# A change to a kernel

A Trainium2 kernel in Tile for eight cores. Each change is traced through the code before it is run; then its result is given, and at the end why.

## The inputs

From the reference program:

~~~python
D_MODEL = 1024
BATCH = 1
SEQ = 512
DEPTH = 2
LRU_WIDTH = D_MODEL
LRU_BLOCKS = 8
LRU_BLOCK = LRU_WIDTH // LRU_BLOCKS
CONV_WIDTH = 4
LRU_C = 8.0
FOX_HEADS = 16
FOX_HEAD_DIM = D_MODEL // FOX_HEADS
FOX_WIDTH = FOX_HEADS * FOX_HEAD_DIM
FOX_BLOCK = 128
MLSTM_HEADS = 8
MLSTM_HEAD_DIM = D_MODEL // MLSTM_HEADS
MLSTM_WIDTH = MLSTM_HEADS * MLSTM_HEAD_DIM
MLSTM_CHUNK = 64
N_BRANCHES = 3
PEER_HEADS = 8
PEER_TOPK = 16
N_KEYS = 128
N_EXPERTS = N_KEYS * N_KEYS
PEER_QDIM = 256
PEER_HALF = PEER_QDIM // 2
PEER_BLOCK = 64
NORM_EPS = 1e-6
IN_SIZES = (LRU_WIDTH, 3 * FOX_WIDTH, FOX_HEADS, 3 * MLSTM_WIDTH, 2 * MLSTM_HEADS, MLSTM_WIDTH, N_BRANCHES * D_MODEL)
IN_COLS = LRU_WIDTH + 3 * FOX_WIDTH + FOX_HEADS + 3 * MLSTM_WIDTH + 2 * MLSTM_HEADS + MLSTM_WIDTH + N_BRANCHES * D_MODEL
kernel_name = 'hybrid_rglru_fox_mlstm_peer'
~~~

The reference program's inputs, by name, type and shape, before any split over the cores:

~~~text
x: bfloat16 [1, 512, 1024]
norm1_w: bfloat16 [2, 1024]
w_in: bfloat16 [2, 1024, 11296]
lru_conv_w: bfloat16 [2, 4, 1024]
lru_conv_b: bfloat16 [2, 1024]
lru_wa: bfloat16 [2, 8, 128, 128]
lru_ba: bfloat16 [2, 1024]
lru_wx: bfloat16 [2, 8, 128, 128]
lru_bx: bfloat16 [2, 1024]
lru_lambda: bfloat16 [2, 1024]
fox_fgate_b: bfloat16 [2, 16]
mlstm_igate_b: bfloat16 [2, 8]
mlstm_fgate_b: bfloat16 [2, 8]
mlstm_norm_w: bfloat16 [2, 1024]
merge_gate_b: bfloat16 [2, 3072]
w_br_lru: bfloat16 [2, 1024, 1024]
w_br_fox: bfloat16 [2, 1024, 1024]
w_br_mlstm: bfloat16 [2, 1024, 1024]
w_out: bfloat16 [2, 1024, 1024]
norm2_w: bfloat16 [2, 1024]
peer_wq: bfloat16 [2, 1024, 2048]
peer_subkeys1: bfloat16 [2, 128, 128]
peer_subkeys2: bfloat16 [2, 128, 128]
peer_u: bfloat16 [2, 16384, 1024]
peer_v: bfloat16 [2, 16384, 1024]
final_norm_w: bfloat16 [1024]
~~~

## The kernel

This version passes the check below. Parts that the changes do not touch are left out, as marked.

~~~python
from contextlib import ExitStack
import concourse.bass as bass
from concourse import mybir
from concourse.kernels.custom_comms.mesh import tile_mesh_allgather_device, tile_mesh_alltoall_device
BF = mybir.dt.bfloat16
F16 = mybir.dt.float16
F32 = mybir.dt.float32
U32 = mybir.dt.uint32
ALU = mybir.AluOpType
AF = mybir.ActivationFunctionType
AX = mybir.AxisListType
G8 = [list(range(8))]
# ... lines 13 to 31 left out
def kernel(tc, ins, outs):
    nc = tc.nc
    V, A, PE, GP, SP = nc.vector, nc.scalar, nc.tensor, nc.gpsimd, nc.sync
    pid = SP.partition_id()
    pidv = V.partition_id()
    NLE, EXPT, GELU = "natural_log_exp_and_others", "exp_and_others", "gelu_apprx_tanh_and_others"
    HF = [slice(0, 32), slice(32, 64)]
    with (
        tc.sbuf_pool(name="const", bufs=1) as cp,
# ... lines 41 to 46 stand in the diff
            return pp.tile([128, 512 if dt == F32 else 1024], dt, name=name, tag="mm")
        def sm_ps(name, dt=F32):
            return pp.tile([128, 512 if dt == F32 else 1024], dt, name=name, tag="sm")
        BUFS = {"E1": 3, "P": 2, "PT": 2, "Et": 2}
        def tl(name, shape, dt, tag):
            return ap_.tile(list(shape), dt, name=name, tag=tag, bufs=BUFS.get(tag, 1))
        def big(name, shape=(128, 8, 1024), dt=BF):
            return wp.tile(list(shape), dt, name=name, tag="big", bufs=5)
        def after(dma, inst):
            tc.add_manual_dep(dma.ins, inst.ins.name,
                              mybir.DependencyInfo(mybir.DependencyClass.Sync, mybir.DependencyReason.SCHED_ONLY),
                              reason="order")
# ... lines 59 to 64 left out
        for i in range(4):
            SP.dma_start(out=x_sb[:, i, :], in_=ins["x"][0, i * 128:(i + 1) * 128, :])
        xo = tl("xo", [64, 1024], BF, "Et")
        for h in range(2):
            SP.dma_start(out=xo[HF[h], :], in_=ins["x"][0, bass.ds(256 * h + pid * 32, 32), :])
        rows = cp.tile([128, 128], BF, name="rows")
        V.memset(rows[:], 0.0)
        SP.dma_start(out=rows[58:64, :],
                     in_=ins["merge_gate_b"].rearrange("l (b c) -> (l b) c", b=3)[:, bass.ds(pid * 128, 128)])
        SEG = dict(lru=0, fq=1024, fk=2048, fv=3072, mq=4112, mk=5136, mv=6160, mo=7200,
                   g0=8224, g1=9248, g2=10272)
        WO = {s: i * 128 for i, s in enumerate(("lru", "fq", "fk", "mq", "mk", "mo", "g0", "g1", "g2", "fv", "mv", "g"))}
        def load_win(l, split=False):
# ... lines 78 to 80 left out
            vv = wt[:, 8 * WO["fv"]:8 * WO["fv"] + 2048].rearrange("p (k c) -> p k c", k=8)
            v["v"] = vv
            v["fv"], v["mv"] = vv[:, :, 0:128], vv[:, :, 128:256]
            wax = wt[:, 8 * 1536:8 * 1536 + 256].rearrange("p (a c) -> p a c", a=2)
            wgl = cp.tile([128, 8, 32], BF, name=f"wgl{l}", tag="wgl")
            def ld(s):
                return SP.dma_start(out=v[s], in_=wl[:, :, bass.ds(SEG[s] + pid * 128, 128)])
            SP.dma_start(out=wgl[:, :, 0:16], in_=wl[:, :, 4096:4112])
            SP.dma_start(out=wgl[:, :, 16:32], in_=wl[:, :, 7184:7200])
            wg = v["g"]
            V.memset(wg, 0.0)
            for c, off in ((0, bass.ds(2 * pidv, 1)), (32, bass.ds(1 + 2 * pidv, 1)),
                           (64, bass.ds(24 + pidv, 1)), (96, bass.ds(16 + pidv, 1))):
                V.tensor_copy(wg[:, :, c:c + 1], wgl[:, :, off])
            ld("lru")
            ld("fq")
# ... lines 97 to 103 stand in the diff
                    if m is not None:
                        after(d, m)
            if split:
                rest(segs[:3])
                return v, lambda m: rest(segs[3:], m)
            rest(segs)
            return v
        w_cur = load_win(0)
        for q, (r, src) in enumerate((
# ... lines 113 to 118 left out
            (A if q % 2 == 0 else GP).dma_start(out=rows[r:r + src.shape[0], :], in_=src)
        gbb = cp.tile([128, 2], BF, name="gbb")
        V.memset(gbb[:], 0.0)
        for p, src in ((0, ins["fox_fgate_b"][:, 0:1]), (32, ins["fox_fgate_b"][:, 1:2]),
                       (64, ins["mlstm_fgate_b"][:, :]), (96, ins["mlstm_igate_b"][:, :])):
            GP.dma_start(out=gbb[p:p + 1, :], in_=src.rearrange("l o -> o l"))
        identh = cp.tile([128, 128], F16, name="identh")
        identb = cp.tile([128, 128], BF, name="identb")
        for t in (identh, identb):
            GP.memset(t[:], 0.0)
            GP.affine_select(t[:], t[:], pattern=[[-1, 128]], compare_op=ALU.not_equal,
                             fill=1.0, base=0, channel_multiplier=1)
        onesb = cp.tile([128, 128], BF, name="onesb")
        V.memset(onesb[:], 1.0)
        maskb = cp.tile([128, 128], F16, name="maskb")
        GP.memset(maskb[:], 0.0)
        GP.affine_select(maskb[:], maskb[:], pattern=[[-1, 128]], compare_op=ALU.is_ge,
                         fill=-60000.0, base=0, channel_multiplier=1)
        mask01 = cp.tile([128, 128], F16, name="mask01")
        GP.memset(mask01[:], 1.0)
        GP.affine_select(mask01[:], mask01[:], pattern=[[1, 128]], compare_op=ALU.is_ge,
                         fill=0.0, base=0, channel_multiplier=-1)
        iota = cp.tile([128, 128], F16, name="iota")
        GP.iota(iota[:], pattern=[[1, 128]], base=0, channel_multiplier=0,
                allow_small_or_imprecise_dtypes=True)
        sel = tl("sel", [128, 16, 8, 16], F16, "C4")
# ... lines 145 to 153 stand in the diff
        V.memset(self_[32:33, 1, :], -1.0)
        V.memset(self_[64:65, 2, :], -1.0)
        V.memset(self_[96:97, 2, :], 1.0)
        selcol = cp.tile([128, 2], F32, name="selcol")
        V.memset(selcol[:], 0.0)
        V.memset(selcol[64:65, 0:1], -1.0)
        V.memset(selcol[96:97, 0:1], 1.0)
        V.memset(selcol[64:65, 1:2], 1.0)
        one11 = cp.tile([128, 1], F32, name="one11")
        V.memset(one11[:], 1.0)
        epsc = cp.tile([128, 1], F32, name="epsc")
        V.memset(epsc[:], EPS)
        tiny = cp.tile([128, 1], F32, name="tiny")
        V.memset(tiny[:], 1e-37)
        ones256 = onesb[:, 0:1].broadcast_to([128, 256])
# ... lines 169 to 171 left out
        ssq = cp.tile([128, 12], F32, name="ssq")
# ... lines 173 to 179 left out
        def scale(i):
            A.activation(ssq[:, 4 + i:5 + i], ssq[:, i:i + 1], AF.Ln, bias=epsc[:], scale=1.0 / 1024)
            A.activation(ssq[:, 8 + i:9 + i], ssq[:, 4 + i:5 + i], AF.Exp, scale=-0.5)
# ... lines 183 to 185 left out
        scale(0)
        stat(2)
        stat(3)
        for i in range(1, 4):
            scale(i)
        cps = sm_ps("cps", BF)
        PE.transpose(cps[:, 0:128], rows[:], identb[:])
        cols = cp.tile([128, 128], F32, name="cols")
# ... lines 194 to 200 left out
        tps = [(mm_ps if k % 2 == 0 else sm_ps)("tp", F16) for k in range(8)]
        for i in range(4):
            for k in range(8):
                PE.transpose(tps[k][:, i * 128:(i + 1) * 128], xs[:, i, k * 128:(k + 1) * 128], identh[:])
        for k in range(8):
            if k % 2 == 0 or k == 7:
                V.tensor_scalar(xnT[:, k, :], tps[k][:, 0:512], n1(0)[:, k:k + 1], None, ALU.mult)
            else:
                A.activation(xnT[:, k, :], tps[k][:, 0:512], AF.Copy, scale=n1(0)[:, k:k + 1])
        gb = cp.tile([128, 2], F32, name="gb")
        A.copy(gb[:], gbb[:])
        half = cp.tile([128, 16], F32, name="half")
# ... lines 213 to 219 left out
        lamt = cp.tile([128, 12], F32, name="lamt")
        lam = cols[:, 54:56]
        A.activation(lamt[:, 0:2], lam, AF.Abs)
        A.activation(lamt[:, 2:4], lamt[:, 0:2], AF.Exp, scale=-1.0)
# ... lines 224 to 226 left out
        kk = cp.tile([128, 4], F32, name="kk")
        V.tensor_scalar(kk[:, 0:2], lamt[:, 8:10], 4.0, None, ALU.mult)
        V.tensor_scalar(kk[:, 2:4], lamt[:, 8:10], -4.0, None, ALU.mult)
        tsel = cp.tile([128, 16], F32, name="tsel")
        V.tensor_reduce(tsel[:], sel[:, :, :, 0], axis=AX.X, op=ALU.add)
        tselh = cp.tile([128, 16], F16, name="tselh")
        V.tensor_copy(tselh[:], tsel[:])
        hmask = cp.tile([128, 8], F32, name="hmask")
        V.tensor_reduce(hmask[:], sel[:, :, :, 0].rearrange("p t h -> p h t"), axis=AX.X, op=ALU.add)
        xT = cp.tile([128, 8, 64], F32, name="xT")
        def own_x():
            xop = sm_ps("xop", BF)
            for k in range(8):
                PE.transpose(xop[:, k * 64:(k + 1) * 64], xo[:, k * 128:(k + 1) * 128], identb[0:64, 0:64])
            V.tensor_copy(xT[:].rearrange("p k t -> p (k t)"), xop[:, 0:512])
        class Rms:
            def __init__(self, wcol, out, sl=slice(0, 64)):
                self.wcol, self.out, self.sl, self.n = wcol, out, sl, sl.stop - sl.start
            def pre(self, ks=slice(0, 8)):
# ... lines 246 to 250 left out
                V.tensor_tensor(self.xw[:, ks, 0:n], xT[:, ks, sl],
                                self.wcol[:, ks].unsqueeze(2).broadcast_to([128, ks.stop - ks.start, n]), ALU.mult)
            def mm(self):
                n = self.n
                ps = sm_ps("rms")
                for k in range(8):
                    PE.matmul(ps[:, 0:n], lhsT=onesb[:], rhs=self.sq[:, k, 0:n], start=(k == 0), stop=(k == 7))
                rs = tl("rs", [128, 2, 64], F32, "rs")
                A.activation(rs[:, 0, 0:n], ps[:, 0:n], AF.Ln, bias=epsc[:], scale=1.0 / 1024)
                A.activation(rs[:, 1, 0:n], rs[:, 0, 0:n], AF.Exp, scale=-0.5)
                V.tensor_tensor(self.out, self.xw[:, :, 0:n], rs[:, 1:2, 0:n].broadcast_to([128, 8, n]), ALU.mult)
        UT = wp.tile([128, 16, 8, 128], BF, name="UT")
        def load_u(l, i):
# ... lines 264 to 276 stand in the diff
                    (V.tensor_copy if i % 2 == 0 else A.copy)(UT[:, i].rearrange("p k e -> p (k e)"), utp[:])
                    self.i += 1
        class Mixer:
            def __init__(self, l, w, xnT):
                self.l, self.w, self.xnT = l, w, xnT
                self.first = None
                self.scr = big(f"scr{l}", (128, 4096), F32)
                self.grow = self.scr[:, 0:2048].rearrange("p (j t) -> p j t", j=4)
                self.gz = self.grow[:, 1, :]
                self.lr = self.grow
                self.negc = self.scr[:, 2048:3072].rearrange("p (j t) -> p j t", j=2)
                self.Mb = self.scr[:, 3072:3584]
                self.og = self.scr[:, 3584:4096]
                self.zp = tl("zp", [128, 515], F32, "zp")
                V.memset(self.zp[:, 0:3], 0.0)
                self.lrx = tl("lrx", [128, 512], F32, "lrx")
                self.fqT = tl("fqT", [128, 512], F16, "fqT")
                self.fkT = tl("fkT", [128, 512], F16, "fkT")
                self.mqT = tl("mqT", [128, 512], F16, "mqT")
                self.mkT = tl("mkT", [128, 512], F16, "mkT")
                self.vx = tl("vx", [128, 4, 257], F16, "vx")
                V.memset(self.vx[:, :, 256:257], 1.0)
                self.xc = tl("xc", [128, 512], F32, "xc")
                self.xch = tl("xch", [128, 512], F16, "E1")
                self.yb = tl("yb", [128, 4, 128], F16, "E1")
                self.snd = tl("snd", [128, 8, 6, 64], F16, "A8")
                self.fst = tl("fst", [128, 4, 3, 2], F32, "fst")
                self.ss = tl("ss", [128, 2, 512], F32, "D4")
                self.col = tl("col", [128, 4, 5], F32, "col")
                self.Em = tl("Em", [128, 1280], F16, "C4")
                self.mst = tl("mst", [128, 4, 12], F32, "mst")
                self.mh = None
                self.mr = tl("mr", [128, 8], F32, "mr")
                self.mhh = None
                self.P, self.PT, self.sp, self.rp = {}, {}, {}, {}
            def proj(self, seg, h):
                ps = mm_ps("proj")
                for k in range(8):
                    m = PE.matmul(ps[:, 0:256], lhsT=self.w[seg][:, k, :], rhs=self.xnT[:, k, 256 * h:256 * h + 256],
# ... lines 316 to 319 left out
            def hs(self, h):
                return slice(256 * h, 256 * h + 256)
# ... lines 322 to 325 left out
            def p_fq(self, h):
                A.activation(self.fqT[:, self.hs(h)], self.proj("fq", h), AF.Copy, scale=0.125)
            def p_fk(self, h):
                V.tensor_copy(self.fkT[:, self.hs(h)], self.proj("fk", h))
            def p_mq(self, h):
                A.activation(self.mqT[:, self.hs(h)], self.proj("mq", h), AF.Copy, scale=128.0 ** -0.5)
            def p_mk(self, h):
                V.tensor_copy(self.mkT[:, self.hs(h)], self.proj("mk", h))
            def p_v(self, i):
                vps = mm_ps("vps")
                for k in range(8):
                    PE.matmul(vps[:, 0:256], lhsT=self.xnT[:, k, i * 128:(i + 1) * 128], rhs=self.w["v"][:, k, :],
# ... lines 338 to 343 left out
            def p_gate(self, b, h):
                A.activation(self.slot(3 + b, h), self.tok(self.proj(f"g{b}", h)), AF.Identity, bias=hgb(self.l, b), scale=0.5)
            def p_og(self, h):
                og = self.og[:, self.hs(h)]
                A.activation(og, self.proj("mo", h), AF.Tanh, scale=0.5)
                V.tensor_scalar(og, og, 1.0, hnw(self.l), ALU.add, ALU.mult)
            def g_chain(self, h):
# ... lines 351 to 354 left out
                A.activation(t, t, AF.Exp, scale=-1.0)
                A.activation(t, t, AF.Ln, bias=one11[:])
                V.scalar_tensor_tensor(t, gz, 0.0, t, ALU.min, ALU.subtract)
# ... lines 358 to 361 left out
            def conv(self, h):
                l, zp, hs = self.l, self.zp, self.hs(h)
                xc = self.xc[:, hs]
                o = 256 * h
                V.tensor_scalar(xc, zp[:, 3 + o:259 + o], cw(l, 3), cvec(0, l), ALU.mult, ALU.add)
                for k in range(3):
                    V.scalar_tensor_tensor(xc, zp[:, k + o:k + o + 256], cw(l, k), xc, ALU.mult, ALU.add)
            def lru_gates(self, h):
                hs = self.hs(h)
                A.copy(self.xch[:, hs], self.xc[:, hs])
                rp = self.rp[h] = mm_ps("rp")
                PE.matmul(rp[:, 0:256], lhsT=self.w["wa"], rhs=self.xch[:, hs], start=True, stop=True)
                PE.matmul(rp[:, 256:512], lhsT=self.w["wx"], rhs=self.xch[:, hs], start=True, stop=True)
            def lru_act(self, h):
                l, hs, lr, rp = self.l, self.hs(h), self.lr, self.rp[h]
                t3, l0, l1, l2 = self.lrx[:, hs], lr[:, 0, hs], lr[:, 1, hs], lr[:, 2, hs]
                A.activation(l0, rp[:, 0:256], AF.Tanh, bias=hba(l), scale=0.5)
                A.activation(l1, rp[:, 256:512], AF.Tanh, bias=hbx(l), scale=0.5)
                A.activation(l2, l0, AF.Exp, bias=kk[:, 2 + l:3 + l], scale=kk[:, 2 + l:3 + l])
                A.activation(l0, l0, AF.Tanh, bias=kk[:, l:l + 1], scale=kk[:, l:l + 1])
                V.tensor_tensor(t3, l2, l2, ALU.mult)
                V.scalar_tensor_tensor(t3, t3, 1.0, l0, ALU.add, ALU.mult)
                V.scalar_tensor_tensor(l1, l1, 1.0, self.xc[:, hs], ALU.add, ALU.mult)
            def lru_end(self, h):
                hs, lr, t3 = self.hs(h), self.lr, self.lrx[:, self.hs(h)]
                A.activation(t3, t3, AF.Ln, bias=tiny[:])
                A.activation(t3, t3, AF.Exp, scale=0.5)
# ... lines 389 to 393 left out
            def m_eps(self, h):
                hs = self.hs(h)
                eps_ = sm_ps("eps_")
                PE.matmul(eps_[:, 0:256], lhsT=self_[:, 2, :], rhs=self.grow[:, 3, hs], start=True, stop=True)
                V.tensor_tensor_scan(self.Mb[:, hs], ones256, eps_[:, 0:256], 0.0 if h == 0 else self.Mb[:, 255:256],
                                     ALU.mult, ALU.max)
            def m_col(self, h):
                colp = sm_ps("colp")
                for jj in range(2):
                    j = 2 * h + jj
                    PE.matmul(colp[:, 4 * jj:4 * jj + 2], lhsT=self.grow[:, 3, j * 128:(j + 1) * 128], rhs=selcol[:],
                              start=True, stop=True)
                    PE.matmul(colp[:, 4 * jj + 2:4 * jj + 3], lhsT=self.Mb[0:1, j * 128:(j + 1) * 128], rhs=one11[0:1, :],
# ... lines 407 to 410 left out
                A.activation(c[:, :, 4], c[:, :, 3], AF.Exp, scale=-1.0)
            EB = {0: [(0, [(0, 0, 0), (1, 1, 256)], 384)],
                  1: [(384, [(0, 2, 0), (1, 2, 256)], 512), (896, [(2, 2, 0), (3, 3, 256)], 384)]}
            def epos(self, j, i):
                for base, blks, _ in self.EB[i // 2]:
# ... lines 416 to 418 left out
            def m_sp(self, h):
                for gi, (base, blks, n) in enumerate(self.EB[h]):
                    sp = self.sp[gi] = sm_ps("sp")
                    for j, q0, o in blks:
                        w = (2 * h + 2 - q0) * 128
                        PE.matmul(sp[:, o:o + w], lhsT=self.mkT[:, j * 128:(j + 1) * 128],
                                  rhs=self.mqT[:, q0 * 128:q0 * 128 + w], start=True, stop=True)
            def m_E(self, h):
                for gi, (base, blks, n) in enumerate(self.EB[h]):
                    Et = tl("Et", [128, 512], F32, "Et")
                    for j, q0, o in blks:
                        w = (2 * h + 2 - q0) * 128
                        A.activation(Et[:, o:o + w], self.Mb[:, q0 * 128:q0 * 128 + w], AF.Exp,
                                     bias=self.col[:, j, 0:1], scale=-1.0)
                    E = self.Em[:, base:base + n]
                    V.scalar_tensor_tensor(E, Et[:, 0:n], 1.0, self.sp[gi][:, 0:n], ALU.min, ALU.mult)
# ... lines 435 to 438 left out
            def m_nps(self, h):
# ... lines 440 to 442 left out
                nps = sm_ps("nps")
                for ii in range(2):
                    i = 2 * h + ii
                    for j in range(i + 1):
                        e = self.epos(j, i)
                        PE.matmul(nps[:, 129 * ii:129 * ii + 129], lhsT=self.Em[:, e:e + 128], rhs=self.vx[:, j, 128:257],
# ... lines 449 to 454 left out
                V.tensor_tensor(mh[:, 2 * h:2 * h + 2, :], n3[:, :, 0:128], m2[:, :, 1:2].broadcast_to([128, 2, 128]), ALU.mult)
# ... lines 456 to 458 left out
            def m_ln(self, h):
                mst, mh, mr = self.mst, self.mh, self.mr
                A.activation(mr[:, 2 * h:2 * h + 2], mst[:, 2 * h:2 * h + 2, 9], AF.Ln, bias=epsc[:])
                A.activation(mr[:, 4 + 2 * h:6 + 2 * h], mr[:, 2 * h:2 * h + 2], AF.Exp, scale=-0.5)
                if self.mhh is None:
                    self.mhh = tl("mhh", [128, 4, 128], F16, "mhh")
                for i in (2 * h, 2 * h + 1):
                    V.tensor_scalar(self.mhh[:, i, :], mh[:, i, :], mst[:, i, 8:9], mr[:, 4 + i:5 + i],
                                    ALU.subtract, ALU.mult)
            def m_out(self, h):
                mtp = sm_ps("mtp", F16)
                for i in range(2):
                    PE.transpose(mtp[:, i * 128:(i + 1) * 128], self.mhh[:, 2 * h + i, :], identh[:])
                V.tensor_tensor(self.slot(2, h), self.tok(mtp[:, 0:256]), self.tok(self.og[:, self.hs(h)]), ALU.mult)
            def f_negc(self, h):
                hs = self.hs(h)
                ncp = sm_ps("ncp")
                for x in range(2):
                    PE.matmul(ncp[:, 256 * x:256 * x + 256], lhsT=self_[:, x, :], rhs=self.grow[:, 3, hs], start=True, stop=True)
                A.copy(self.negc[:, :, hs], ncp[:].rearrange("p (x t) -> p x t", x=2))
            def f_S(self, qt):
                n = (qt + 1) * 128
                fst = self.fst[:, qt]
                for x in range(2):
                    S = mm_ps("S")
                    hp = slice(64 * x, 64 * x + 64)
                    PE.matmul(S[:, 0:n], lhsT=self.fqT[hp, qt * 128:n], rhs=self.fkT[hp, 0:n], start=True, stop=False)
                    PE.matmul(S[:, n - 128:n], lhsT=identh[:], rhs=maskb[:], start=False, stop=True)
# ... lines 487 to 489 left out
            def f_E(self, qt):
# ... lines 491 to 493 left out
                for x in range(2):
                    A.activation(P[:, x, 0:n], self.ss[:, x, 0:n], AF.Exp, bias=fst[:, 1, x:x + 1],
                                 accum_out=fst[:, 2, x:x + 1])
                V.reciprocal(fst[:, 0, :], fst[:, 2, :])
            def f_T(self, qt):
                n = (qt + 1) * 128
                ptp = sm_ps("ptp", F16)
                for x in range(2):
                    for j in range(qt + 1):
                        PE.transpose(ptp[:, x * n + j * 128:x * n + (j + 1) * 128], self.P[qt][:, x, j * 128:(j + 1) * 128],
# ... lines 504 to 506 left out
            def f_O(self, qt):
                n = (qt + 1) * 128
                op = sm_ps("op")
                for x in range(2):
                    for j in range(qt + 1):
                        PE.matmul(op[:, 64 * x:64 * x + 64], lhsT=self.PT[qt][:, x * n + j * 128:x * n + (j + 1) * 128],
                                  rhs=self.vx[:, j, 64 * x:64 * x + 64], start=(j == 0), stop=(j == qt))
                V.tensor_tensor(self.yb[:, qt, :].rearrange("p (x d) -> p x d", x=2),
                                op[:, 0:128].rearrange("p (x d) -> p x d", x=2),
                                self.fst[:, qt, 0, :].unsqueeze(2).broadcast_to([128, 2, 64]), ALU.mult)
            def f_Y(self, qt):
                ytp = sm_ps("ytp", F16)
                PE.transpose(ytp[:, 0:128], self.yb[:, qt, :], identh[:])
                r0 = 4 * (qt % 2)
                V.tensor_copy(self.snd[:, r0:r0 + 4, 1, HF[qt // 2]], ytp[:, 0:128].rearrange("p (r j) -> p r j", r=4))
            def whole(self, us):
                seq(self, us, "g0 lru0 g1 lru1")
                own_x()
                seq(self, us, """gch0 conv0 fq0 gch1 conv1 fk0 fix0 fix1 mq0 mk0 lrug0 v0 eps0 negc0 v1 lrug1
                    EXPT lact0 og0 S0 col0 lact1 og1 sp0 NLE E0 eps1 negc1 S1 mE0 fq1 T0 E1 lend0 fk1 mq1 nps0 O0 T1
                    lend1 mk1 Y0 col1 O1 ln0 v2 S2 sp1 Y1 v3 E2 mout0 lout0 S3 mE1 gate00 gate01 T2 E3 lout1
                    gate10 gate11 T3 nps1 O2 gate20 O3 Y2 ln1 gate21 u Y3 mout1""")
            def part1(self, us, hook1, hook2):
                seq(self, us, "g0 lru0 fq0")
                hook1()
                seq(self, us, "gch0 conv0 fk0 v0")
                hook2()
                seq(self, us, """fix0 v1 lrug0 mq0 eps0 negc0 EXPT lact0 og0 mk0 S0 col0 sp0 E0 gate00 S1 mE0 gate10 T0
                    E1 gate20 nps0""")
            def part2(self, us):
                seq(self, us, """g1 lru1 NLE gch1 O0 T1 fq1 conv1 fk1 fix1 lend0 Y0 mq1 O1 mk1 eps1 negc1 ln0 v2 lrug1 Y1
                    EXPT lact1 og1 NLE v3 mout0 lout0 S2 col1 sp1 u E2 S3 mE1 gate01 T2 E3 gate11 T3 lend1 nps1 O2
                    gate21 O3 Y2 ln1 lout1 u Y3 mout1""")
        def seq(m, us, text):
            names = dict(g=m.p_g, lru=m.p_lru, fq=m.p_fq, fk=m.p_fk, mq=m.p_mq, mk=m.p_mk, v=m.p_v, og=m.p_og,
                         gch=m.g_chain, fix=m.g_fix, conv=m.conv, lrug=m.lru_gates, lact=m.lru_act, lend=m.lru_end,
                         lout=m.lru_out, eps=m.m_eps, col=m.m_col, sp=m.m_sp, mE=m.m_E, nps=m.m_nps, ln=m.m_ln,
                         mout=m.m_out, negc=m.f_negc, S=m.f_S, E=m.f_E, T=m.f_T, O=m.f_O, Y=m.f_Y)
            for t in text.split():
                if t in ("EXPT", "NLE"):
                    preload(EXPT if t == "EXPT" else NLE)
                elif t == "u":
                    us.go(1)
                elif t.startswith("gate"):
                    m.p_gate(int(t[4]), int(t[5]))
                else:
                    names[t[:-1]](int(t[-1]))
# ... lines 554 to 566 stand in the diff
                vp = mm_ps("vp")
                for i in range(16):
                    m = PE.matmul(vp[:, 0:256], lhsT=self.vt[i // 8][:, i % 8, k * 128:(k + 1) * 128],
                              rhs=self.wrc[hh][:, :, i, :], start=(i == 0), stop=(i == 15))
                (V.tensor_copy if k % 2 == 0 else A.copy)(
                    self.ysn[:, :, k, :], vp[:, 0:256].rearrange("p (r t) -> p r t", r=8))
                return m
            def send(self):
# ... lines 575 to 577 left out
            def red(self, hh):
                yp = sm_ps("yp")
                for r in range(8):
                    PE.matmul(yp[:, 0:256], lhsT=identh[:], rhs=self.yrc[:, r].rearrange("p k t -> p (k t)"),
                              start=(r == 0), stop=(r == 7))
                V.tensor_tensor(xT[:, :, HF[hh]], xT[:, :, HF[hh]],
                                yp[:, 0:256].rearrange("p (k t) -> p k t", k=8), ALU.add)
        def final_half(hh, rms, fT):
            ob = tl("ob", [32, 1024], BF, "Et")
            fp = sm_ps("fp", BF)
            for k in range(8):
                PE.transpose(fp[0:32, k * 128:(k + 1) * 128], fT[:, k, :], identb[:])
            V.tensor_copy(ob[:, 0:512], fp[0:32, 0:512])
            A.copy(ob[:, 512:1024], fp[0:32, 512:1024])
            og_ = big(f"og{hh}", (32, 8, 1024))
            tile_mesh_allgather_device(tc, og_[:], ob[:], "R p f -> S p R f", replica_groups=G8)
            SP.dma_start(out=outs[0][0, 256 * hh:256 * hh + 256, :].rearrange("(r t) d -> t r d", r=8), in_=og_[:])
        def load_merge(l, dep):
            wbr = []
            for nme in ("w_br_lru", "w_br_fox", "w_br_mlstm", "w_out"):
                t = big(f"{nme}_{l}")
                for q in range(4):
                    d = SP.dma_start(out=t[:, 2 * q:2 * q + 2, :],
                                     in_=ins[nme][l].rearrange("(k p) c -> p k c", p=128)[:, 2 * q:2 * q + 2, :])
                    if dep is not None:
                        after(d, dep)
                wbr.append(t)
            return wbr[:3], wbr[3]
        def load_sub(l):
            t = tl("subn", [128, 2, 128], BF, "subn")
            SP.dma_start(out=t[:, 0, :], in_=ins["peer_subkeys1"][l])
# ... lines 609 to 615 stand in the diff
            if l == 0:
                wbr, wo = load_merge(0, None)
                subn = load_sub(0)
                for i in range(12):
                    load_u(0, i)
                mix.whole(us)
            else:
                subn = load_sub(1)
                mix.part2(us)
# ... lines 625 to 630 left out
            sbp = sm_ps("sbp", BF)
            for j in range(2):
                PE.transpose(sbp[:, j * 128:(j + 1) * 128], subn[:, j, :], identb[:])
            V.tensor_copy(subT[:].rearrange("p j n -> p (j n)"), sbp[:, 0:256])
            wq = [wp.tile([128, 8, 1024], BF, name=f"wq0_{l}", tag="win"), big(f"wq1_{l}")]
            us.go(8 if l == 0 else 8)
# ... lines 637 to 641 left out
            for b in range(3):
                mps = [mm_ps("mp")]
                mps.append(mm_ps("mp") if b == 2 else mps[0])
                for j in range(8):
                    for k in range(8):
                        mp = mps[j // 4]
                        m = PE.matmul(mp[:, j * 64:(j + 1) * 64], lhsT=wbr[b][:, k, j * 128:(j + 1) * 128],
                                      rhs=rcv[:, k, b, :], start=(k == 0), stop=(k == 7))
                        if b == 0 and j == 0 and k == 0:
                            for hf in range(2):
                                for q in range(4):
                                    after(SP.dma_start(out=wq[hf][:, 2 * q:2 * q + 2, :],
                                                       in_=ins["peer_wq"][l].rearrange("(k p) c -> p k c", p=128)[
                                                           :, 2 * q:2 * q + 2, hf * 1024:(hf + 1) * 1024]), m)
                        if k == 7 and j % 4 == 3 and b == 2:
                            js = slice(j - 3, j + 1)
# ... lines 658 to 666 left out
            us.go(1 if l == 0 else 2)
            hown = tl("hown", [128, 8, 64], F16, "hown")
            r2 = Rms(n2(l), hown[:])
            xps = [mm_ps("xp"), mm_ps("xp")]
            for jh in range(2):
                xp = xps[jh]
                ks = slice(4 * jh, 4 * jh + 4)
                for j in range(4):
                    for k in range(8):
                        PE.matmul(xp[:, j * 64:(j + 1) * 64], lhsT=wo[:, k, (4 * jh + j) * 128:(4 * jh + j + 1) * 128],
# ... lines 677 to 680 left out
            us.go(1)
            r2.mm()
            us.go(16)
# ... lines 684 to 687 left out
            qps = [sm_ps("qp"), sm_ps("qp")]
            for hw in range(2):
                for hf in range(2):
                    for h in range(4 * hw, 4 * hw + 4):
                        c = (h % 4) * 256 + hf * 128
                        for k in range(8):
                            PE.matmul(qps[hf][:, h * 64:(h + 1) * 64], lhsT=wq[hw][:, k, c:c + 128],
                                      rhs=hown[:, k, :], start=(k == 0), stop=(k == 7))
            sps = [sm_ps("s1p"), sm_ps("s2p")]
            for hf in range(2):
                (V.tensor_copy if hf == 0 else A.copy)(
                    qT[:, hf], qps[hf][:].rearrange("p (h t T) -> p T t h", h=8, T=4))
            for hf in range(2):
                for T in range(4):
                    PE.matmul(sps[hf][:, T * 128:(T + 1) * 128], lhsT=qT[:, hf, T].rearrange("p t h -> p (t h)"),
                              rhs=subT[:, hf, :], start=True, stop=True)
            vsrc = ins["peer_v"][l].rearrange("(i p) d -> p i d", p=128)
            act = big(f"act{l}", (128, 16, 512), F16)
            wrb = big(f"wr{l}", (128, 2, 8, 16, 32), F16)
            vt = [big(f"v{j}_{l}") for j in range(2)]
            wsnb = big(f"wsn{l}", (128, 2, 8, 16, 8, 4), F16)
# ... lines 709 to 717 stand in the diff
                V.match_replace(tr1[:], v1[:, T, 0:8], s1, NEG)
# ... lines 719 to 725 stand in the diff
            V.tensor_tensor(cand[:, :, 0:64].rearrange("p T (a b) -> p T a b", a=4),
                            v1[:, :, 0:4].unsqueeze(3).broadcast_to([128, 4, 4, 16]),
                            v2[:].unsqueeze(2).broadcast_to([128, 4, 4, 16]), ALU.add)
            V.tensor_tensor(cand[:, :, 64:100].rearrange("p T (a b) -> p T a b", a=12),
                            v1[:, :, 4:16].unsqueeze(3).broadcast_to([128, 4, 12, 3]),
                            v2[:, :, 0:3].unsqueeze(2).broadcast_to([128, 4, 12, 3]), ALU.add)
            ct = tl("ct", [128, 4, 16], F32, "ct")
            for T in range(4):
                cr = tl("cr", [128, 100], F32, "mqT")
                V.max(ct[:, T, 0:8], cand[:, T, :])
                V.match_replace(cr[:], ct[:, T, 0:8], cand[:, T, :], NEG)
                V.max(ct[:, T, 8:16], cr[:])
            b16 = lambda a: a.broadcast_to([128, 4, 16])
            sm = tl("sm", [128, 8, 4, 16], F32, "mh")
            z = tl("z", [128, 8, 4], F32, "z")
            V.tensor_tensor(sm[:, 0], ct[:], b16(ct[:, :, 0:1]), ALU.subtract)
            V.tensor_tensor(sm[:, 2], v1[:], b16(v1[:, :, 0:1]), ALU.subtract)
            V.scalar_tensor_tensor(z[:, 2, :], v1[:, :, 0], -1.0, v1[:, :, 0], ALU.mult, ALU.max)
            V.scalar_tensor_tensor(z[:, 3, :], v2[:, :, 0], -1.0, v2[:, :, 0], ALU.mult, ALU.max)
            V.tensor_tensor(z[:, 2, :], z[:, 2, :], z[:, 3, :], ALU.add)
            V.tensor_tensor(z[:, 2, :], z[:, 2, :], sm[:, 0, :, 15], ALU.subtract)
            V.tensor_tensor(z[:, 4, :], ct[:, :, 15], v2[:, :, 0], ALU.subtract)
# ... lines 748 to 809 stand in the diff
                for j in range(2):
                    PE.matmul(rows3[:, 64 + j * 64 + T * 16:64 + j * 64 + T * 16 + 16], lhsT=zh[:, j, T, :],
# ... lines 812 to 832 stand in the diff
            wrc = [wrb[:, 0], wrb[:, 1]]
            wsn = [wsnb[:, 0], wsnb[:, 1]]
            def w_mm(t, pa):
                hh, tt = t // 8, t % 8
                wps = mm_ps("wps")
                for T in range(4):
                    PE.matmul(wps[:, T * 128:(T + 1) * 128], lhsT=pa[0][:, T, :], rhs=pa[1][:, T, :], start=True, stop=True)
                A.copy(wsn[hh][:, :, :, tt, :].rearrange("p c i T -> p (c i) T"),
                       wps[:].rearrange("p (T ci) -> p ci T", T=4))
                if tt == 7:
                    tile_mesh_alltoall_device(tc, wrc[hh].rearrange("p r i t -> p r (i t)"),
# ... lines 844 to 882 stand in the diff
            vph.coef(1)
            for k in range(3):
                vph.k(1, k)
            vph2 = Vphase(l, act, wrc, vt)
            vph2.yrc = yA
            preload(NLE)
            vph2.red(0)
            if l == 0:
# ... lines 891 to 896 left out
            vph.k(1, 3)
# ... lines 898 to 902 left out
                        tc, xnT[:, :, 256 * h:256 * h + 256].rearrange("p k (r t) -> p k r t", r=8), xown[:, :, HF[h]],
                        "R p k t -> S p k R t", replica_groups=G8)
                ag(0)
            else:
                vph.k(1, 4)
                final_half(0, rr[0], fTs[0])
            for k in range(4 if l == 0 else 5, 8):
# ... lines 910 to 916 stand in the diff
                    rr[1].pre()
                def rmsb():
                    rr[1].mm()
                    ag(1)
                mix.part1(us_next, redb, rmsb)
            else:
                vph.red(1)
# ... lines 924 to 926 left out
~~~

## The check

Each version is built for the chip and then run in the instruction-level simulator with its race detector on. The run must end, and the outputs must be finite and agree with the reference within bounds. A version can fail by a data race, a semaphore race, a deadlock, NaN or inf, wrong values, a read of memory that it has not written, or a refusal by the build. The simulator fills memory that was never written with NaN and refuses most reads of bytes that still belong to an earlier tile. Tile gives a tile its slot at its first write; tiles of one tag take their slots in the order in which the code first writes them, while other ready work may be reordered; a deadlock over slots is found when the kernel is built. The race detector takes semaphore waits and drains, with what follows from them, as order. Queue order serves between TensorE's matmuls and transposes, except in the row-tile case below; on another engine it does not order a compute instruction's write after an earlier compute instruction's read, whatever the distance. It also counts as data races, when nothing orders them, two engines on one PSUM bank and 32-partition quadrant, reads included; two matmuls from different row tiles of one tiling mode into one bank and quadrant; and two Pool instructions in which different Q7 cores both read or both write the same 16 partitions, the cores being counted from each operand's start partition. A wait on an engine's compute instruction covers its earlier compute instructions. Most reads of SBUF or PSUM bytes last written under another tensor's name are refused, padding included.

## Change 1, to the kernel above

~~~diff
--- before.py
+++ after.py
@@ -41,6 +41,7 @@
         tc.sbuf_pool(name="wts", bufs=1) as wp,
         tc.sbuf_pool(name="act", bufs=1) as ap_,
         tc.psum_pool(name="ps", bufs=4) as pp,
+        tc.tile_pool(name="dr", bufs=1, space=bass.MemoryType.DRAM) as dp,
         tc.manual_schedule(engines={mybir.EngineType.PE, mybir.EngineType.Activation, mybir.EngineType.SP}),
     ):
         def mm_ps(name, dt=F32):
@@ -97,7 +98,7 @@
             SP.dma_start(out=wax[:, 0, :], in_=ins["lru_wa"][l, 0])
             SP.dma_start(out=wax[:, 1, :], in_=ins["lru_wx"][l, 0])
             v["wa"], v["wx"] = wax[:, 0, :], wax[:, 1, :]
-            segs = ("fk", "fv", "mv", "mq", "mk", "mo", "g0", "g1", "g2") if l else ("fk", "mo", "fv", "mv", "g0", "mq", "mk", "g1", "g2")
+            segs = ("fk", "fv", "mv", "mq", "mk", "mo", "g0", "g1", "g2") if l else ("fk", "mq", "mk", "fv", "mv", "mo", "g0", "g1", "g2")
             def rest(ss, m=None):
                 for s in ss:
                     d = ld(s)
@@ -145,9 +146,6 @@
         GP.memset(sel[:], 0.0)
         GP.affine_select(sel[:], sel[:], pattern=[[-8, 16], [-1, 8], [0, 16]],
                          compare_op=ALU.not_equal, fill=1.0, base=0, channel_multiplier=1)
-        sel2 = cp.tile([128, 8, 8, 16], F16, name="sel2")
-        GP.tensor_copy(sel2[0:64], sel[0:64, 0:8])
-        GP.tensor_copy(sel2[64:128], sel[64:128, 8:16])
         self_ = cp.tile([128, 3, 128], F32, name="selrows")
         V.memset(self_[:], 0.0)
         V.memset(self_[0:1, 0, :], -1.0)
@@ -264,13 +262,13 @@
             return SP.dma_start(out=UT[:, i].rearrange("p k e -> p (k e)"),
                                 in_=ins["peer_u"][l][i * 128:(i + 1) * 128, :])
         class Ustream:
-            def __init__(self, end):
-                self.i, self.end = 0, end
+            def __init__(self, end, od):
+                self.i, self.end, self.od = 0, end, od
             def go(self, n):
                 for _ in range(n):
-                    i = self.i
-                    if i >= self.end:
+                    if self.i >= self.end:
                         return
+                    i = self.od[self.i]
                     utp = mm_ps("utp", BF)
                     for k in range(8):
                         PE.transpose(utp[:, k * 128:(k + 1) * 128], UT[:, i, k, :], identb[:])
@@ -554,13 +552,13 @@
         class Vphase:
             def __init__(self, l, act, wrc, vt):
                 self.l, self.act, self.wrc, self.vt = l, act, wrc, vt
-            def coef(self, hh, groups=(0, 1, 2, 3)):
+            def coef(self, hh, groups=(0, 1, 2, 3), last=True):
                 for i4 in groups:
                     s4 = slice(4 * i4, 4 * i4 + 4)
                     wv_ = self.wrc[hh][:, :, s4, :].rearrange("p r i t -> p i r t")
                     V.tensor_tensor(wv_, self.act[:].rearrange("p i (r t) -> p i r t", r=8)[:, s4, :, HF[hh]],
                                     wv_, ALU.mult)
-                if 3 not in groups:
+                if not last:
                     return
                 self.ysn = tl("ysn", [128, 8, 8, 32], F16, "D4")
             def k(self, hh, k):
@@ -609,7 +607,7 @@
             SP.dma_start(out=t[:, 1, :], in_=ins["peer_subkeys2"][l])
             return t
         mix = Mixer(0, w_cur, xnT)
-        us_next = Ustream(12)
+        us_next = Ustream(12, list(range(16)))
         for l in range(2):
             w = w_cur
             us = us_next
@@ -709,9 +707,14 @@
             v1 = tl("v1", [128, 4, 16], F32, "v1")
             v2 = tl("v2", [128, 4, 16], F32, "v2")
             i1 = tl("i1", [128, 4, 16], U32, "i1")
+            sT = [[sps[j][:, T * 128:(T + 1) * 128] for T in range(4)] for j in range(2)]
             for T in range(4):
-                s1 = sps[0][:, T * 128:(T + 1) * 128]
-                s2 = sps[1][:, T * 128:(T + 1) * 128]
+                V.max(v2[:, T, 0:8], sT[1][T])
+            sc = tl("sc", [128, 4, 128], F32, "Et")
+            V.tensor_tensor(sc[:], sps[1][:].rearrange("p (T n) -> p T n", T=4),
+                            v2[:, :, 0:1].broadcast_to([128, 4, 128]), ALU.subtract)
+            for T in range(4):
+                s1, s2 = sT[0][T], sT[1][T]
                 tr1 = tl("tr1", [128, 128], F32, "mkT")
                 tr2 = tl("tr2", [128, 128], F32, "fqT")
                 V.max(v1[:, T, 0:8], s1)
@@ -719,7 +722,6 @@
                 V.max(v1[:, T, 8:16], tr1[:])
                 V.max_index(i1[:, T, 0:8], v1[:, T, 0:8], s1)
                 V.max_index(i1[:, T, 8:16], v1[:, T, 8:16], tr1[:])
-                V.max(v2[:, T, 0:8], s2)
                 V.match_replace(tr2[:], v2[:, T, 0:8], s2, NEG)
                 V.max(v2[:, T, 8:16], tr2[:])
             cand = tl("cand", [128, 4, 100], F32, "vx")
@@ -748,62 +750,63 @@
             V.scalar_tensor_tensor(z[:, 5, :], z[:, 2, :], -(2.0 ** -19), z[:, 4, :], ALU.mult, ALU.add)
             V.tensor_tensor(sm[:, 5], b16(z[:, 5, :].unsqueeze(2)), v1[:], ALU.subtract)
             V.tensor_scalar(sm[:, 5], sm[:, 5], 1.0, None, ALU.min)
-            sc = tl("sc", [128, 4, 128], F32, "Et")
-            V.tensor_tensor(sc[:], sps[1][:].rearrange("p (T n) -> p T n", T=4),
-                            v2[:, :, 0:1].broadcast_to([128, 4, 128]), ALU.subtract)
+            scf = sc[:].rearrange("p T n -> p (T n)")
+            A.activation(scf, scf, AF.Exp)
+            erd = dp.tile([128, 512], F32, name=f"erd{l}")
+            SP.dma_start(out=erd[:], in_=scf)
+            erdv = erd[:].rearrange("(t h) n -> h t n", h=8)
+            o8 = us.od[0]
+            erb = [wrb[:].rearrange("p a r i t -> p (a r i t)").bitcast(F32).rearrange("p (s n) -> p s n", n=512),
+                   UT[:, o8:o8 + 8].rearrange("p s k e -> p s (k e)").bitcast(F32)]
+            def er_load(j):
+                for x in range(16):
+                    SP.dma_start(out=erb[j][8 * x:8 * x + 8], in_=erdv[:, 8 * j:8 * j + 8])
+            er_load(0)
             def load_v(j, m):
                 for q in range(4):
                     after(SP.dma_start(out=vt[j][:, 2 * q:2 * q + 2, :],
                                        in_=vsrc[:, 8 * j + 2 * q:8 * j + 2 * q + 2, :]), m)
-            up_ = [None]
-            def u_tile(i, part=0):
-                if us.i <= i + 1:
-                    us.end = 16
-                    us.go(i + 2 - us.i)
-                up = up_[0] = mm_ps("up") if part < 2 else up_[0]
-                for k in ((0, 1, 2, 3, 4, 5, 6, 7), (0, 1, 2, 3), (4, 5, 6, 7))[part]:
+            up_, un = [None], [0]
+            def u_run(n):
+                for _ in range(n):
+                    q, k = un[0] // 8, un[0] % 8
+                    un[0] += 1
+                    i = us.od[q]
+                    if k == 0:
+                        if us.i <= q + 1:
+                            us.end = 16
+                            us.go(q + 2 - us.i)
+                        up_[0] = mm_ps("up")
+                    up = up_[0]
                     m = PE.matmul(up[:], lhsT=UT[:, i, k, :], rhs=hnT[:, k, :], start=(k == 0), stop=(k == 7))
-                if part == 1:
-                    return
-                if i == 0:
-                    if l == 0:
-                        for ii in range(12, 16):
-                            after(load_u(0, ii), m)
-                    load_v(0, m)
-                A.activation(act[:, i, :], up[:], AF.Gelu_apprx_tanh)
+                    if k == 7:
+                        if q == 0:
+                            if l == 0:
+                                for ii in range(12, 16):
+                                    after(load_u(0, ii), m)
+                            load_v(0, m)
+                        A.activation(act[:, i, :], up[:], AF.Gelu_apprx_tanh)
+                return m
             preload(GELU)
-            ui = 0
-            while ui < 6:
-                u_tile(ui)
-                ui += 1
+            u_run(40)
             preload(NLE)
-            ehl = tl("ehl", [128, 2, 512], F16, "xc")
-            elo = tl("elo", [128, 512], F16, "mkT")
-            scf = sc[:].rearrange("p T n -> p (T n)")
-            A.activation(scf, scf, AF.Exp)
             A.activation(sm[:, 6], sm[:, 5], AF.Exp)
             A.activation(sm[:, 1], sm[:, 0], AF.Exp)
             A.activation(sm[:, 3], sm[:, 2], AF.Exp)
-            for hh, hp in enumerate((slice(0, 64), slice(64, 128))):
-                A.activation(ehl[hp, hh, :], scf[hp, :], AF.Copy, scale=4096.0)
-                V.scalar_tensor_tensor(elo[hp, :], scf[hp, :], 4096.0, ehl[hp, hh, :], ALU.mult, ALU.subtract)
-                SP.dma_start(out=ehl[slice(64, 128) if hh == 0 else slice(0, 64), hh, :], in_=elo[hp, :])
             preload(GELU)
             V.tensor_reduce(z[:, 0, :], sm[:, 1], axis=AX.X, op=ALU.add)
             V.reciprocal(z[:, 1, :], z[:, 0, :])
             V.tensor_tensor(sm[:, 4], sm[:, 3], b16(z[:, 1, :].unsqueeze(2)), ALU.mult)
-            V.tensor_scalar(sm[:, 5], sm[:, 6], 4096.0, None, ALU.mult)
             V.tensor_copy(sm[:, 7], i1[:])
             zz = tl("zz", [128, 4096], mybir.dt.uint8, "C4")
             zq = zz[:, 0:2048].bitcast(F32).rearrange("p (T n) -> p T n", T=4)
             zh = zz[:, 2048:4096].bitcast(F16).rearrange("p (j T n) -> p j T n", j=2, T=4)
-            hm = hmask[:].unsqueeze(1).unsqueeze(3).broadcast_to([128, 4, 8, 16])
-            for o, j in ((zq, 5), (zh[:, 0], 4), (zh[:, 1], 7)):
-                V.tensor_tensor(o.rearrange("p T (h k) -> p T h k", h=8),
-                                sm[:, j].unsqueeze(2).broadcast_to([128, 4, 8, 16]), hm, ALU.mult)
-            for _ in range(3):
-                u_tile(ui)
-                ui += 1
+            hm = hmask[:].unsqueeze(1).unsqueeze(2).broadcast_to([128, 4, 16, 8])
+            for o, j in ((zq, 6), (zh[:, 0], 4), (zh[:, 1], 7)):
+                V.tensor_tensor(o.rearrange("p T (k h) -> p T k h", h=8),
+                                sm[:, j].unsqueeze(3).broadcast_to([128, 4, 16, 8]), hm, ALU.mult)
+            m_u = u_run(24)
+            er_load(1)
             rows3 = sm_ps("rows3")
             for T in range(4):
                 PE.matmul(rows3[:, T * 16:T * 16 + 16], lhsT=zq[:, T, :], rhs=tsel[:], start=True, stop=True)
@@ -812,21 +815,15 @@
                               rhs=tselh[:], start=True, stop=True)
             rw = tl("rw", [128, 3, 4, 16], F32, "rw")
             V.tensor_copy(rw[:].rearrange("p j T t -> p (j T t)"), rows3[:, 0:192])
-            er_last, pair = [None], [None]
-            def er_mm(t):
-                er = sm_ps("er")
-                er_last[0] = PE.matmul(er[:], lhsT=sel2[:, t % 8].rearrange("p h k -> p (h k)"), rhs=ehl[:, t // 8, :],
-                          start=True, stop=True)
-                ec = tl("ec", [128, 512], F16, "E1")
-                A.activation(ec[:], er[:], AF.Copy, scale=1.0 / 4096)
-                return er, ec
-            def p_mm(t, er, ec):
+            pair = [None]
+            def p_mm(t):
                 if t % 2 == 0:
                     pair[0] = tl("Pm", [128, 2, 4, 128], F16, "P"), tl("Am", [128, 2, 4, 128], F16, "PT")
                 Pm, Am = pair[0][0][:, t % 2], pair[0][1][:, t % 2]
+                er = erb[t // 8][:, t % 8]
                 for T in range(4):
-                    V.scalar_tensor_tensor(Pm[:, T, :], er[:, T * 128:(T + 1) * 128], rw[:, 0, T, t:t + 1],
-                                           ec[:, T * 128:(T + 1) * 128], ALU.is_ge, ALU.mult)
+                    e = er[:, T * 128:(T + 1) * 128]
+                    V.scalar_tensor_tensor(Pm[:, T, :], e, rw[:, 0, T, t:t + 1], e, ALU.is_ge, ALU.mult)
                     (V if T < 2 else GP).tensor_scalar(Am[:, T, :], iota[:], rw[:, 2, T, t:t + 1], rw[:, 1, T, t:t + 1],
                                                        ALU.is_equal, ALU.mult)
                 return Pm, Am
@@ -844,39 +841,32 @@
                                               wsn[hh].rearrange("p c i t T -> p c (i t T)"), replica_groups=G8)
             vph = Vphase(l, act, wrc, vt)
             vk = 0
-            while ui < 10:
-                u_tile(ui)
-                ui += 1
-            ers = [er_mm(0), er_mm(1)]
-            pa = p_mm(0, *ers[0])
-            load_v(1, er_last[0])
+            load_v(1, m_u)
             if l == 0:
                 w_cur, win_rest = load_win(1, True)
-            for t in range(16):
-                if t == 10:
-                    vph.coef(0, (0, 1, 2))
-                if t < 14:
-                    ers.append(er_mm(t + 2))
-                nxt = p_mm(t + 1, *ers[t + 1]) if t < 15 else None
-                if l == 0 and t == 9:
-                    win_rest(er_last[0])
-                if t < 12:
-                    u_tile(10 + t // 2, 1 + t % 2)
-                if t == 11:
-                    vph.coef(0, (3,))
-                if t >= 12:
-                    vph.k(0, vk)
-                    vk += 1
-                w_mm(t, pa)
-                pa = nxt
+            with tc.manual_schedule(engines={mybir.EngineType.DVE}):
+                pa = p_mm(0)
+                for t in range(16):
+                    nxt = p_mm(t + 1) if t < 15 else None
+                    if t < 12:
+                        m = u_run(6 if t % 3 == 0 else 5)
+                        if l == 0 and t == 9:
+                            win_rest(m)
+                    else:
+                        vph.k(0, vk)
+                        vk += 1
+                    if t in (10, 11):
+                        vph.coef(0, [us.od[4 * g] // 4 for g in ((0, 1) if t == 10 else (2, 3))], t == 11)
+                    w_mm(t, pa)
+                    pa = nxt
             if l == 0:
-                for i in range(8):
-                    after(load_u(1, i), er_last[0])
+                for i in range(8, 16):
+                    after(load_u(1, i), m)
             while vk < 8:
                 m = vph.k(0, vk)
                 vk += 1
                 if l == 0 and vk == 5:
-                    for i in range(8, 16):
+                    for i in range(8):
                         after(load_u(1, i), m)
             vph.send()
             yA = vph.yrc
@@ -910,7 +900,7 @@
                 vph.k(1, k)
             vph.send()
             if l == 0:
-                us_next = Ustream(16)
+                us_next = Ustream(16, list(range(8, 16)) + list(range(8)))
                 mix = Mixer(1, w_cur, xnT)
                 def redb():
                     vph.red(1)
~~~

### Trace

1. The hunks, in order.
- A DRAM pool `dp` (bufs=1) is added.
- The layer-0 `segs` load order changes.
- `sel2` is removed (two Pool copies).
- `Ustream` gains an order list `od`.
- `coef` gains `last`.
- The first `Ustream` gets `range(16)`.
- The `v2` top-8 and `sc` (tag "Et") move up.
- The Exp of `sc` moves up, is stored to `erd`, and is reloaded into `erb[0]` (bytes of `wrb`) and `erb[1]` (eight slots of `UT`).
- `u_tile` becomes `u_run`. `ehl`, `elo`, `ec` and `er` go. `zq` takes `sm[:, 6]` with columns (k h).
- `p_mm` reads SBUF, and the t loop runs under a DVE manual schedule.
- The `load_u(1, i)` order is swapped, and the second `Ustream` runs 8..15 then 0..7.

2. Segments and `sel2`. The nine names are the same and `segs[:3]` serves only layer 1, whose tuple is unchanged. `sel2` was read only in `er_mm`, which is gone. `sel` still feeds `tsel` and `hmask`.

3. `sc` moved up. Are its inputs ready? `V.max(v2[:, T, 0:8], sT[1][T])` runs for four T before `v2[:, :, 0:1]` is read. The subtraction has one PSUM input, which VectorE allows. `match_replace` then reads `s2`, untouched, since `sc` is a separate tile. "Et" is still 2048 bytes with 2 slots.

4. The layout of the reload. Row of `sc` = t*8+h, from `qT ... "p t h -> p (t h)"`. `erdv` is [h=8, t=16, 512]. `erb[j][8 * x:8 * x + 8]` has 8 partitions × 8 × 512, and `erdv[:, 8 * j:8 * j + 8]` is 8 × 8 × 512, so the shapes agree. x = 0, 7, 15 covers partitions 0–7, 56–63, 120–127, so all 128 are written. Partition p holds head p%8. `p_mm(9)` takes `erb[1][:, 1]`, that is t = 8+1.

5. Do the thresholds use the same partitions? `zq` column k*8+h is `sm[:, 6]` times `hmask`, as `"p T (k h)"` against [128,4,16,8] shows. The matmul with `tsel` leaves one row (t,h), so `rw` partition k*8+h matches head p%8. `zh` uses the same order. `w_mm` sums over all partitions, so the new permutation is harmless. The scale 4096 is gone on both sides: `er` was 4096·e against 4096·`sm[:, 6]`; now it is e against `sm[:, 6]`. The product was `ec` = e and is still e.

6. Bytes of `erb[0]`. `wrb` is 2·8·16·32·2 = 16384 bytes per partition, that is 4096 F32, 8 × 512. Does the all-to-all overwrite it while it is read? `p_mm(7)` is written at t=6, and the call that writes `wrc[0]` sits in `w_mm(7)`; even `p_mm(8)` precedes it. The writer comes after every reader under the same tile, so Tile has the write-after-read to track. For a peer's write the helper's readiness exchange must follow that tracking; its body is not printed. The other half is written at t=15. `coef(0)` reads `wrb[:, 0]` at t=10, after the call.

7. Bytes of `erb[1]`. Each `UT` slot is 8·128·2 = 2048 bytes = 512 F32. The reload follows `u_run(40)` and `u_run(24)`, 64 matmuls, q=0..7. In layer 0 `o8`=0 and slots 0–7 are done; in layer 1 `o8`=8 and `od[0..7]` = 8..15 are done. Does a late transpose still touch them? `us.go` runs ahead to q+1 only, at larger positions, so no.

8. `u_run` counts. In the loop t=0,3,6,9 give 24 and eight trips of 5 give 40; with 64 before, 128 = 16·8. At q=15 `us.i`=16, so `go(1)` returns at `self.i >= self.end`. Layer 0 loads slots 12–15 at q=0; the first transpose of slot 12 comes at q=11. `up` stays open across at most two `wps` of tag "mm", with 4 banks; up, wps, wps, up' fit, and each has its own bank, so no `first_mm` clears another group.

9. `coef`. At t=10 123 matmuls have been issued, so q≤14 is done; the groups are 0,1 (layer 0) or 2,3 (layer 1), which are q=0..7. At t=11 all 128 are issued before the rest. `last` then makes `ysn`, ahead of `vph.k(0, 0)` at t=12.

10. Can the DVE order cycle? `p_mm(4)` at t=3 needs a "P" slot freed by `w_mm(1)`, earlier on PE. The utp copy of slot 12 follows `p_mm(t+1)` on DVE, and its tile is needed only at the next q. The `coef` at t=10 waits for an all-to-all fed by `w_mm(0..7)`, all earlier. At t=11 it waits for the last Gelu, whose matmuls precede `w_mm(11)`. No cycle appears. How the builder nests two `manual_schedule` contexts is not printed.

11. "big" slots. The first writes now run wrb, vt0, act, vt1, wsnb. The earlier holders are three branch weights, `wo` and `wq1`, whose last reads are all earlier PE work. SP order is store, `er_load(0)`, `load_v(0)`, `er_load(1)`, `load_v(1)`; each waits on earlier work only. No SBUF tile is added.

12. Layer-1 loads. Slots 8–15 are loaded after m, the last u matmul. Slots 0–7, which hold `erb[1]`, are loaded at `vk == 5`, after `p_mm(15)` was written at t=14, so Tile sees those reads. Layer 1 then consumes 8..15 first.

13. DRAM round trip. The Trainium skill's DMA page says a DMA that reads what an earlier one wrote must wait on the first one's semaphore. `erd` is a Tile tile with the writer before the readers, so that wait is generated.

14. New operands. The `scalar_tensor_tensor` reads `e` twice from SBUF, both from partition 0, so no quadrants differ. Pool still touches only `iota`, `rw` and `Am`, none in PSUM.

15. Weighing. No fault was found. The riskiest access is `erb[0]` inside the all-to-all's destination, closed by `p_mm(t + 1)` standing before `w_mm(t, pa)`. Nested scheduling and the unseen helper leave some doubt. The forecast is a pass.

Verdict before the run: it passes the check (chance of passing: 80 in 100).

### Result

The version passed the check.

## Why change 1 passed

A near version read memory that it had not written, or went out of bounds:

~~~text
concourse.bass_interp.WorkerFailure: Worker process crashed during simulation: 2 (exit code 1), 3 (exit code 1), 5 (exit code 1), 6 (exit code 1), 7 (exit code 1)
Worker 2 raised RuntimeError: Attempt to read data for sbuf tensor act1_3700 (id: 188) accessed memory that's potentially conflicting with
- rcv1_3093 (line 55, id: 177)
(The other workers' errors are in this exception's `raised`, and on stderr.)
~~~

From that version to this one:

~~~diff
--- before.py
+++ after.py
@@ -553,5 +553,5 @@
             def __init__(self, l, act, wrc, vt):
                 self.l, self.act, self.wrc, self.vt = l, act, wrc, vt
-            def coef(self, hh, groups=(0, 1, 2, 3)):
+            def coef(self, hh, groups=(0, 1, 2, 3), last=True):
                 for i4 in groups:
                     s4 = slice(4 * i4, 4 * i4 + 4)
@@ -559,5 +559,5 @@
                     V.tensor_tensor(wv_, self.act[:].rearrange("p i (r t) -> p i r t", r=8)[:, s4, :, HF[hh]],
                                     wv_, ALU.mult)
-                if 3 not in groups:
+                if not last:
                     return
                 self.ysn = tl("ysn", [128, 8, 8, 32], F16, "D4")
@@ -857,5 +857,5 @@
                         vk += 1
                     if t in (10, 11):
-                        vph.coef(0, (0, 1) if t == 10 else (2, 3))
+                        vph.coef(0, [us.od[4 * g] // 4 for g in ((0, 1) if t == 10 else (2, 3))], t == 11)
                     w_mm(t, pa)
                     pa = nxt
~~~

The place that could most easily break is the first `coef` at t=10 in layer 1. There `Ustream(16, list(range(8, 16)) + list(range(8)))` makes the u tiles finish as 8..15, then 0..7. By the end of t=10's `u_run`, 64 + 24 + 35 = 123 matmuls are issued, so positions 0..14 are complete; position 15, u tile 7, lacks five. Its `A.activation(act[:, i, :], ...)` is issued at t=11.

`[us.od[4 * g] // 4 for g in ((0, 1) if t == 10 else (2, 3))]` gives groups 2, 3 (tiles 8..15) at t=10 and 0, 1 at t=11 in layer 1; in layer 0 it gives 0, 1, then 2, 3. Each read thus follows its writer in the code.

The near version passed `(0, 1)` at t=10 in both layers. In layer 1 that reads `act[:, 7]` before the code writes it, so no earlier write exists to wait for, and the bytes were still the previous holder's. The message says so: a read of `act1` conflicts with `rcv1`. Layer 0, in natural order, is safe. The rule that such a read is refused comes from the stated check and the message.

The trace in hindsight. The forecast was right. Step 9 decided it: 123 matmuls at t=10, and groups 2, 3 first in layer 1, both recounted and correct. Step 15 named `erb[0]` as the riskiest access; the near run failed instead at the `act` read that step 9 had closed.

Step 11 is false in "The earlier holders are three branch weights, `wo` and `wq1`": the message shows `rcv1`, made by the `big` helper, among them, and `act1` lay on its bytes. One branch weight had likely given way already. The allocation of `rcv` is left out.

Steps 6, 10 and 13 rested on the unprinted all-to-all body, the nested `manual_schedule` and Tile's tracking of `erd`. The pass settles these doubts for the simulator only; a chip was not run.

To carry over. When a change alters the order in which slices of a buffer are produced, recount, per layer, which slices are written before each partial consumer in code order. Derive the consumer's groups from the same order list as the producer.
